# A change to a kernel

A Trainium2 kernel in raw Bass. Each change is traced through the code before it is run; then its result is given, and at the end why.

## The inputs

From the reference program:

~~~python
D_MODEL = 1024
BATCH = 1
SEQ = 256
DEPTH = 1
RET_HEADS = 8
RET_DK = 64
RET_DV = 128
RET_CHUNK = 128
ROPE_BASE = 10000.0
SB_HEADS = 8
SB_DH = 64
SB_BLOCK = 128
PEER_HEADS = 8
N_KEYS = 128
N_EXPERTS = N_KEYS * N_KEYS
PEER_TOPK = 16
PEER_DKEY = 256
PEER_CHUNK = 128
EPS = 1e-6
RET_QK = RET_HEADS * RET_DK
RET_V = RET_HEADS * RET_DV
SB_W = SB_HEADS * SB_DH
IN_SIZES = (RET_QK, RET_QK, RET_V, RET_V, SB_W, SB_W, SB_W, D_MODEL, D_MODEL)
IN_WIDTH = sum(IN_SIZES)
D_MIX = D_MODEL
ATTN_HEADS = 8
ATTN_HD = 64
ATTN_W = ATTN_HEADS * ATTN_HD
MOBA_BLOCK = 256
MOBA_TOPK = 3
Q_BLOCK = 128
REC_HEADS = 4
REC_DK = 128
REC_DV = 128
REC_W = REC_HEADS * REC_DK
REC_VW = REC_HEADS * REC_DV
REC_CHUNK = 64
PEER_NKEYS = 128
PEER_N = PEER_NKEYS * PEER_NKEYS
PEER_TOKEN_BLOCK = 128
NORM_EPS = 1e-6
IN_WIDTHS = [ATTN_W, ATTN_W, ATTN_W, REC_W, REC_W, REC_VW, REC_VW]
IN_COLS = sum(IN_WIDTHS)
IN_SPLITS = [int(c) for c in np.cumsum(IN_WIDTHS)[:-1]]
def setup_inputs(seed=0):
    out = dict(first_inputs(seed))
    for name, value in second_inputs(seed + 1).items():
        if name != "x":
            out[name + "_2"] = value
    return out
def setup_inputs(seed=0):
    import zlib
    import numpy as np
    out = dict(_drawn_inputs(seed))
    spreads = {}
    factors = {'ret_q_norm': 3.087,
     'ret_k_norm': 3.537,
     'ret_group_norm': 3.331,
     'sb_q_norm': 4.626,
     'sb_k_norm': 4.966,
     'rec_norm_g_2': 3.239,
     'norm2_g_2': 5.721}
    for name, (base, spread) in spreads.items():
        noise = np.random.default_rng([zlib.crc32(name.encode()), seed]).standard_normal(out[name].shape)
        drawn = base * np.exp(spread * noise) if base else spread * noise
        out[name] = __import__('jax').numpy.asarray(drawn.astype(out[name].dtype))
    for name, factor in factors.items():
        out[name] = (out[name] * factor).astype(out[name].dtype)
    return out
~~~

## The kernel

This version passes the check below. Parts that the changes do not touch are left out, as marked.

~~~python
from contextlib import ExitStack
import numpy as np
import concourse.bass as bass
from concourse import mybir
P = 128
F32 = mybir.dt.float32
F16 = mybir.dt.float16
F32R = mybir.dt.float32r
U32 = mybir.dt.uint32
ALU = mybir.AluOpType
ACT = mybir.ActivationFunctionType
AX = mybir.AxisListType
D = 1024
S = 256
TT = S // P
KC = D // P
EPS = 1e-6
HEADS = 8
HD = 64
RDV = 128
# ... lines 21 to 28 left out
IN1 = [("rq", 0, 512), ("rk", 512, 512), ("rv", 1024, 1024), ("sq", 3072, 512), ("sk", 3584, 512),
       ("sv", 4096, 512), ("rg", 2048, 1024), ("gb", 5632, 1024), ("ga", 4608, 1024)]
# ... lines 31 to 68 left out
NORM_GROUPS = (((0, 2),), ((0, 2),), ((0, 2),), ((0, 2),), ((0, 1), (1, 2)))
TURN_BANK = ((0, 1, 2, 3), (0, 1, 2, 3), (6, 7, 0, 2), (0, 1, 2, 3))
SCALE_BANK = (6, 7, 3, 7)
RAW_AT = 22528
# ... lines 73 to 80 stand in the diff
    for s in range(len(IN1_SLOTS)):
        if s == len(IN1_SLOTS) - 1:
            steps.append(("sb_split", 0))
        steps.append(("proj", s))
        for i in range(4):
            if s == HEADNORM[i]:
                steps.append(("headnorm", i))
            if s == HEADNORM[i] + (4 if i < 2 else 3):
# ... lines 89 to 108 stand in the diff
def schedule2():
    steps = []
    for s in range(len(IN2_SLOTS)):
        def pairs(late):
            return [h for h in range(PAIRS) if SCORES_AT[h] + late == s]
        level = s - LEVEL_AT[0] if s in LEVEL_AT else None
        if s == LEVEL_AT[-1] + 1:
            steps.append(("rec_level", 8))
        for h in pairs(1):
            steps.append(("m_norm", h))
        if level is not None:
            steps.append(("rec_factors", level + 1))
        if s == len(IN2_SLOTS) - 1:
            steps.append(("rec_norm", 0))
            steps.append(("proj_half", s))
            for h in pairs(2):
                steps.append(("m_values", h))
        steps.append(("proj", s))
        if s == 1:
            steps.append(("rec_prep", 0))
        if s == 2:
            steps.append(("rec_sums", 0))
        if s == 3:
            steps.append(("rec_decay", 1))
        if s < len(IN2_SLOTS) - 1:
            for h in pairs(2):
                steps.append(("m_values", h))
        if level is not None:
            steps.append(("rec_level", level))
            steps.append(("rec_take", level))
        if s == 12:
            steps.append(("rec_values", 0))
        for h in pairs(1):
            steps.append(("m_turn", h))
        for h in pairs(0):
            steps.append(("m_scores", h))
        if level is not None and level + 2 <= 8:
            steps.append(("rec_decay", level + 2))
    steps.append(("rec_gate", 0))
    return steps
def block_program(nc, weights, const1, const2, gains, keys_in, x, out):
    with ExitStack() as ctx:
        def sb(name, shape, dt=F32):
            return ctx.enter_context(nc.sbuf_tensor(name, shape, dt))
        def over_at(name, base, at, shape, dt=F32):
            return nc.alloc_sbuf_tensor_at(name, shape, dt, offset=offset_of[base] + at)
        def sem(name):
            return ctx.enter_context(nc.semaphore(name))
# ... lines 157 to 175 left out
        ps = ctx.enter_context(nc.psum_tensor("ps", [P, 8, 512], F32))
# ... lines 177 to 183 left out
        scale = scale_row.rearrange("p (t c) -> p t c", t=TT)
# ... lines 185 to 205 left out
        at = 0
        xs, at = carve(at, TT, D)
        raw1 = {}
        for n, _, w in IN1:
            raw1[n], at = carve(at, TT, w)
        tmpA, at = carve(at, TT, 512)
        tmpB_at = at
        tmpB, at = carve(at, TT, 512)
        headsT1 = {}
# ... lines 215 to 217 left out
        c1, at = carve(at, const1.shape[1])
        retm, at = carve(at, 2, 384)
        rety, _ = carve(TT * D, TT, HEADS, RDV)
        sbt_at = at
        sbt, at = carve(at, 2, 6, 384)
        keys1, at = carve(at, 2, NKEY)
# ... lines 224 to 226 left out
        sbT, _ = carve(start + 4 * TT * 512, HEADS // 2, S)
# ... lines 228 to 241 left out
        dmask = col(HEADS * 384).rearrange("p (h c) -> p h c", h=HEADS)
        tri = col(P)
        ones = col(P)
# ... lines 245 to 249 left out
        at = TT * D
# ... lines 251 to 256 left out
        c2, at = carve(at, const2.shape[1])
        ml, at = carve(at, 2, 384)
        mpT, at = carve(at, 2, 384)
        cum, at = carve(at, REC_H, TT, P)
        kk, at = carve(at, REC_H, TT, P)
        dlt, at = carve(at, REC_H, TT, P)
        qL, at = carve(at, REC_H, TT, P)
        kL, at = carve(at, REC_H, TT, P)
        qL2, _ = carve(0, REC_H, TT, P)
        kL2, _ = carve(REC_H * S, REC_H, TT, P)
        Ssum, at = carve(at, TT, REC_H, P)
        Sx, at = carve(at, REC_H, P)
        ry, at = carve(at, TT, REC_H, P)
        rt, at = carve(at, TT, REC_H, P)
# ... lines 271 to 316 left out
        dve_step = sem("dve_step")
# ... lines 318 to 339 left out
        hTc = sem("head_transposed_copied")
        rs_ready = sem("ret_scores_ready")
        rm_ready = sem("ret_masked_ready")
        rv_ready = sem("ret_values_ready")
        rv_copied = sem("ret_values_copied")
# ... lines 345 to 351 left out
        z_ready = sem("sb_scores_ready")
        ln_ready = sem("sb_log_ready")
        stay_ready = sem("sb_stay_ready")
        later_ready = sem("sb_later_ready")
        arg_ready = sem("sb_arg_ready")
        wexp_ready = sem("sb_exp_ready")
        w_ready = sem("sb_weights_ready")
        so_ready = sem("sb_out_ready")
        so_copied = sem("sb_out_copied")
# ... lines 361 to 395 left out
        for b in (1, 2):
            peer.append({n: sem(f"peer{b}_{n}") for n in (
# ... lines 398 to 403 left out
        def part(k, u):
            w = D // NORM_PARTS[k]
            return slice(u * w, (u + 1) * w)
        def bank(i, a=0, b=512):
            return ps[:, i, a:b]
# ... lines 409 to 419 stand in the diff
            def load(k, j):
                sp.dma_start(ring[:, j, :], weights[k * RING + j]).then_inc(slot_in[j], 16)
            def load_x(half):
                c = slice(half * 512, (half + 1) * 512)
# ... lines 424 to 449 left out
        def _(pool):
            def lows(first, end, places):
                with pool.Fori(first, end) as k:
                    for j in places:
                        pool.wait_ge(hi_ready[j], k + 1)
                        pool.tensor_tensor(wlo[:, j, :], ring[:, j, :], whi[:, j, :].bitcast(F32), ALU.subtract)\
                            .then_inc(lo_ready[j], 1)
            for j in range(2):
                pool.wait_ge(hi_ready[j], 1)
                pool.tensor_tensor(wlo[:, j, 512:], ring[:, j, 512:], whi[:, j, 512:].bitcast(F32), ALU.subtract)\
                    .then_inc(lo_ready[j], 1)
            for j in range(2, RING):
                pool.wait_ge(hi_ready[j], 1)
                pool.tensor_tensor(wlo[:, j, :], ring[:, j, :], whi[:, j, :].bitcast(F32), ALU.subtract)\
# ... lines 464 to 477 left out
        def _(pe):
# ... lines 479 to 602 left out
            def rows(h):
                return slice(HD * (h % 2), HD * (h % 2) + HD)
# ... lines 605 to 607 left out
                turns(2, 3)
            def out_unit(lhs, i, u, free, **how):
                def last_turned():
# ... lines 611 to 616 stand in the diff
                        if i == 0:
                            first_unit()
                        elif i < FIRST_GATE:
                            natural(H, HALVES * i, i, (proj_copied, i - 1) if i >= 2 else None)
                        else:
                            columns(H, HALVES * i, i, (proj_copied, i - 1) if i < FIRST_GATE + 2 else (gate_scaled, i - 1 - FIRST_GATE))
                    elif what == "scale":
                        pe.wait_ge(hready, 2)
                        scale_turns(0)
                    elif what == "headT":
                        name = ("rq", "rk", "sq", "sk")[i]
                        pe.wait_ge(hready, i + 1)
                        for r in range(2):
                            if i:
                                pe.wait_ge(hTc, 2 * i + r - 1)
# ... lines 632 to 638 stand in the diff
                        if i == 0:
# ... lines 640 to 690 stand in the diff
                    columns((sbhi, sblo), FIRST["sb"] + u, u, (gate_scaled, gates - 1 + u) if u < 2 else (ya_used, u - 1),
# ... lines 692 to 698 stand in the diff
                for u in range(4):
                    out_unit((mhi, mlo), 0, u, (o_used, u - 1) if u >= 2 else (ya_used, 7 + u),
                             left=None if u else (high_at(mix_hi, 0), left_at(LEFT["mix"])))
            base2 = FIRST_GATE
            def unit_taken(i):
                return col_copied if IN2_COLUMNS[i] else proj_copied, IN2_DONE[i] + (0 if IN2_COLUMNS[i] else base2)
            def pair_values(i):
# ... lines 706 to 709 left out
                for k, at, q in ((0, slice(0, S), slice(0, S)), (1, slice(S, S + P), slice(P, S))):
                    for h in range(2):
                        c = (2 * i + h) * HD
                        mm = pe.matmul(ps[rows(h), 1, q], raw2["va"][:, k, c:c + HD], mpT[:, h, at], start=k == 0, stop=k == 1,
                                       skip_group_check=True)
                mm.then_inc(m_out, 1)
            def attention2():
                for what, i in schedule2():
# ... lines 718 to 727 left out
                    elif what == "m_scores":
# ... lines 729 to 732 left out
                        for t in range(TT):
                            for h in range(2):
                                q, kT = colT["qa"][rows(h), i, :], colT["ka"][rows(h), i, :]
                                if t == 0:
                                    mm = pe.matmul(bank(PAIR_BANK + h, 0, P), q[:, 0:P], kT[:, 0:P], start=True, stop=True)
                                else:
                                    mm = pe.matmul(bank(PAIR_BANK + h, P, P + S), q[:, P:S], kT, start=True, stop=True)
# ... lines 740 to 804 left out
            def experts(b, keys):
# ... lines 806 to 826 left out
                for h in range(1, HEADS + 1):
# ... lines 828 to 835 left out
                    if h:
# ... lines 837 to 842 left out
                        for t in range(TT):
                            for c in range(2):
                                kT = keys[:, c if b == 0 else 2 * g + c, :]
# ... lines 846 to 860 left out
                def low_beside_tile(j, b):
                    for kc in range(KC):
                        c = slice(kc * P, (kc + 1) * P)
                        pe.matmul(bank(b), whi[:, j, c], hboth[:, :, kc, :], start=kc == 0, stop=False, skip_group_check=True)
                        mm = pe.matmul(bank(b, 0, S), wlo[:, j, c], hhi[:, kc, :], start=False, stop=kc == KC - 1,
                                       skip_group_check=True)
# ... lines 867 to 986 left out
        def _(eng):
            steps = [0]
            def settle(ins):
                steps[0] += 1
                ins.then_inc(act_step, 1)
                eng.wait_ge(act_step, steps[0])
# ... lines 993 to 1008 left out
            def highs_to(end):
                for m in range(split[0], end):
# ... lines 1011 to 1013 left out
                    eng.activation(whi[:, m % RING, :], ring[:, m % RING, :], ACT.Copy).then_inc(hi_ready[m % RING], 1)
                split[0] = end
            def turned(k):
                for b in range(4):
                    eng.wait_ge(ret_gated, 4 * k + b + 1)
                    eng.activation(hhi[:, 2 * b:2 * b + 2, :], bank(b).rearrange("p (j c) -> p j c", j=2), ACT.Copy)\
# ... lines 1020 to 1032 left out
            def rows(h):
                return slice(HD * (h % 2), HD * (h % 2) + HD)
# ... lines 1035 to 1038 left out
            def attention1():
                for what, i in schedule1():
                    if what == "proj":
# ... lines 1042 to 1047 left out
                        if name in squares1:
                            for t in range(TT):
                                eng.activation(squares1[name][:, t, off:off + SC], out[:, t, :], ACT.Square, scale=token_scale(t))\
                                   .then_inc(hsq, 1)
                        if i < FIRST_GATE:
                            eng.activation(raw1[name][:, 0, off:off + SC], out[:, 0, :], ACT.Copy, scale=token_scale(0))
                            eng.activation(raw1[name][:, 1, off:off + SC], out[:, 1, :], ACT.Copy, scale=token_scale(1))\
# ... lines 1055 to 1059 left out
                    elif what == "headnorm":
                        eng.wait_ge(hsum, i + 1)
                        eng.activation(stat[:, 7, :], stat[:, 5, :], ACT.Sqrt, bias=eps[:, 0:1], scale=1.0 / HD).then_inc(hstd, 1)
                    elif what == "headT":
                        name = ("rq", "rk", "sq", "sk")[i]
# ... lines 1065 to 1075 stand in the diff
                    elif what == "ret_norm" and i == 4:
                        eng.wait_ge(rg_var, 1)
# ... lines 1078 to 1096 stand in the diff
                highs_to(FIRST["sb"] + 2 + RING)
                turned(0)
                highs_to(FIRST["ret"] + RING)
                for b in range(4):
                    highs_to(FIRST["ret"] + HALVES * (b + 1) + RING)
                    eng.wait_ge(mix_ready, b + 1)
                    eng.activation(mhi[:, 2 * b:2 * b + 2, :], bank(b).rearrange("p (j c) -> p j c", j=2), ACT.Copy).then_inc(mix_hi, 1)
                residual_squares(0)
            def attention2():
                base = FIRST_GATE
                for what, i in schedule2():
                    if what == "proj_half":
                        highs_to(FIRST["in2"] + HALVES * i + 1 + RING)
                    elif what == "proj":
                        name, off = IN2_SLOTS[i]
                        if IN2_COLUMNS[i]:
# ... lines 1113 to 1117 left out
                            if name == "fr":
# ... lines 1119 to 1121 left out
                                for h in (2 * i, 2 * i + 1):
                                    f = colT["fr"][:, h, :]
                                    eng.activation(f, f, ACT.Identity, bias=lbs[:, 6, h:h + 1], scale=lbs[:, 7, h:h + 1])\
                                       .then_inc(fr_bound, 1)
                        else:
                            eng.wait_ge(slot_used, FIRST["in2"] + HALVES * (i + 1))
                            out, func = bank(4 + i % 2).rearrange("p (t c) -> p t c", t=2), FUNC.get(name, ACT.Copy)
                            eng.activation(raw2[name][:, 0, off:off + SC], out[:, 0, :], func, scale=token_scale(0))
                            eng.activation(raw2[name][:, 1, off:off + SC], out[:, 1, :], func, scale=token_scale(1))\
                               .then_inc(proj_copied, 1)
                            highs_to(FIRST["in2"] + HALVES * (i + 1) + RING)
                    elif what == "m_scores":
                        eng.wait_ge(m_max, i + 1)
                        for h in range(2):
                            for t in range(TT):
                                c = slice(0, P) if t == 0 else slice(P, P + S)
                                eng.activation(ml[:, h, c], ml[:, h, c], ACT.Exp, bias=mstat(h, 0, t),
                                               accum_out=mstat(h, 1, t)).then_inc(m_exp, 1)
                    elif what == "m_norm":
                        eng.wait_ge(m_rec, i + 1)
                        for h in range(2):
                            for t in range(TT):
                                c = slice(0, P) if t == 0 else slice(P, P + S)
                                eng.activation(ml[:, h, c], ml[:, h, c], ACT.Copy, scale=mstat(h, 2, t)).then_inc(m_prob, 1)
                    elif what == "m_turn":
# ... lines 1147 to 1149 left out
                        eng.activation(mpT, ps[:, 0:2, 0:384], ACT.Copy).then_inc(m_Tc, 1)
                    elif what == "m_values":
                        eng.wait_ge(m_out, i + 1)
                        eng.activation(chi[:, i, :], bank(1, 0, S), ACT.Copy).then_inc(c_hi, 1)
                    elif what == "rec_prep":
                        eng.wait_ge(fr_bound, REC_H)
                        eng.activation(dlt.rearrange("p h t c -> p (h t c)"), colT["fr"].rearrange("p h c -> p (h c)"),
                                       ACT.Ln).then_inc(g_log, 1)
                    elif what == "rec_decay":
                        eng.wait_ge(g_dlt, i)
                        if i < 8:
                            v, h = level(dlt, i)
                            eng.activation(v[:, :, h:], v[:, :, h:], ACT.Exp)
                            eng.activation(v[:, :, 0:h], v[:, :, 0:h], ACT.Exp, scale=-1.0).then_inc(g_exp, 1)
                        else:
                            eng.activation(dlt[:, :, 0, :], dlt[:, :, 0, :], ACT.Exp, scale=-1.0)
                            eng.activation(dlt[:, :, 1, :], cum[:, :, 1, :], ACT.Exp).then_inc(g_exp, 1)
                    elif what == "rec_level" and i == 8:
                        eng.wait_ge(g_s, TT * 8 + 1)
                        eng.activation(Sx.rearrange("p h c -> p (h c)"), bank(6), ACT.Copy).then_inc(g_sx, 1)
# ... lines 1170 to 1179 left out
                for b in range(2):
                    eng.wait_ge(t_ready, 4 + b + 1)
                    eng.activation(chi[:, 4 + 2 * b:6 + 2 * b, :], bank(6 + b).rearrange("p (j c) -> p j c", j=2),
                                   ACT.Copy).then_inc(t_copied, 1)
                highs_to(FIRST["out2"] + RING)
                residual_squares(1)
            def experts(b):
                n = peer[b]
                first_q, first_u, first_v = FIRST[f"q{b + 1}"], FIRST[f"u{b + 1}"], FIRST[f"v{b + 1}"]
                def high(m, j, k=0):
                    eng.wait_ge(slot_in[j], k * 16 + 16 * (m // RING + 1))
                    eng.wait_ge(slot_used, k * RING + (m - RING + 1))
                    eng.activation(whi[:, j, :], ring[:, j, :], ACT.Copy).then_inc(hi_ready[j], 1)
# ... lines 1193 to 1222 left out
                def take_low(k, j):
                    b = BESIDE_BANK[j // 2]
                    eng.activation(act[:, bass.ds(k * RING + j, 2), :], ps[:, b:b + 2, S:2 * S], ACT.Copy).then_inc(n["u_low"], 1)
# ... lines 1226 to 1241 left out
                def left(p, j):
                    eng.activation(shi[:, j, :, :], act[:, bass.ds(p * 2, 2), :], ACT.Copy).then_inc(n["shi_ready"], 1)
# ... lines 1244 to 1248 left out
                eng.activation(esel[:, :, 2, :, :].rearrange("p t h k -> p t (h k)"),
                               esel[:, :, 2, :, :].rearrange("p t h k -> p t (h k)"), ACT.Exp).then_inc(n["exp_ready"], 1)
# ... lines 1251 to 1283 left out
                if b == 0:
# ... lines 1285 to 1289 left out
                    eng.activation(lbs[:, 4:6, :], lbs[:, 2:4, :], ACT.Exp).then_inc(g_lbe, 1)
# ... lines 1291 to 1296 left out
            def first_right_half(j):
                eng.wait_ge(slot_in[j], 16)
                eng.activation(whi[:, j, 512:], ring[:, j, 512:], ACT.Copy).then_inc(hi_ready[j], 1)
# ... lines 1300 to 1344 left out
        def _(eng):
            steps = [0]
            def tick(ins):
                steps[0] += 1
                ins.then_inc(dve_step, 1)
            def settle(ins):
                tick(ins)
                eng.wait_ge(dve_step, steps[0])
# ... lines 1353 to 1356 left out
            def sums(k, g):
# ... lines 1358 to 1361 left out
                eng.tensor_scalar(stat[:, 1, a:b], stat[:, 1, a:b], 1.0 / D, EPS, ALU.mult, ALU.add).then_inc(nvar, 1)
# ... lines 1363 to 1366 left out
            def raw_low(k, b, lo, hi):
                eng.wait_ge(n_hi, KC * k + 2 * b + 2)
                for c in (2 * b, 2 * b + 1):
                    j = c % 2
                    last = eng.scalar_tensor_tensor(lo[:, c, :], bank(TURN_BANK[k][b], j * S, (j + 1) * S), gcol[:, k, c:c + 1],
                                                    hi[:, c, :].bitcast(F32), ALU.mult, ALU.subtract)
                last.then_inc(left_ready, 1)
            def scale_rows(k):
                eng.wait_ge(nrec, NORM_AT[k] + 1)
                eng.tensor_copy(scale, stat[:, 3, 0:TT].unsqueeze(2).to_broadcast([P, TT, P])).then_inc(nscale, 1)
            def take_scale(k):
                eng.wait_ge(nR, k + 1)
                settle(eng.tensor_copy(scale_row, bank(SCALE_BANK[k], 0, S)))
# ... lines 1380 to 1386 left out
            def normed_lows(i):
                for b in range(4):
                    c = slice(2 * b, 2 * b + 2)
                    eng.wait_ge(xh_ready, 4 * i + b + 1)
                    eng.tensor_tensor(hlo[:, c, :], turned(b), hhi[:, c, :].bitcast(F32), ALU.subtract).then_inc(xl_ready, 1)
            def rest(b, src, hi=hhi, lo=hlo):
                c = slice(2 * b, 2 * b + 2)
                eng.tensor_tensor(lo[:, c, :], src, hi[:, c, :].bitcast(F32), ALU.subtract).then_inc(left_ready, 1)
            def rows(h):
                return slice(HD * (h % 2), HD * (h % 2) + HD)
            def turned(i):
                return bank(i).rearrange("p (j c) -> p j c", j=2)
            def over(ap, n):
                return ap.unsqueeze(2).to_broadcast([P, ap.shape[1], n])
            def attention1():
                eng.wait_ge(left_ready, LEFT["in1"] + 4)
                for k in range(2):
                    tick(eng.tensor_tensor(rope_gain[:, k], rope[:, :, 2 * k:2 * k + 2, :],
                                           hgain[:, k:k + 1, :].unsqueeze(2).to_broadcast([P, TT, 2, HD]), ALU.mult))
                tick(eng.tensor_scalar(head_gain[:, 0], hgain[:, 2, :], HD ** -0.5, None, ALU.mult))
                tick(eng.tensor_copy(head_gain[:, 1], hgain[:, 3, :]))
# ... lines 1408 to 1411 left out
                R = scale_row.unsqueeze(1).to_broadcast([P, 2, S])
                for what, i in schedule1():
# ... lines 1414 to 1416 left out
                        eng.tensor_tensor(gateT[name][:, off // P:off // P + 2, :], bank(4 + i % 2).rearrange("p (j t) -> p j t", j=2),
                                          R, ALU.mult).then_inc(gate_scaled, 1)
                        if i in DVE_SPLITS:
                            high_copy(HALVES * i + 1 + RING)
# ... lines 1421 to 1427 stand in the diff
                        high_copy(HALVES * i + 1 + RING)
                    elif what == "headnorm":
                        name = ("rq", "rk", "sq", "sk")[i]
                        X = tiles(raw1[name])
# ... lines 1432 to 1434 left out
                        eng.tensor_reduce(stat[:, 5, :], tiles(squares1[name]), AX.X, ALU.add).then_inc(hsum, 1)
                        eng.wait_ge(hstd, i + 1)
                        settle(eng.reciprocal(head_scale, stat[:, 7, :]))
                        eng.wait_ge(proj_copied, HEADNORM[i] + 1)
                        settle(eng.tensor_tensor(X, X, over(head_scale, HD), ALU.mult))
                        if i < 2:
                            X4, A4 = (v.rearrange("p (t h) c -> p t h c", t=TT) for v in (X, tiles(tmpA)))
                            cs, sn = (rope_gain[:, i, :, k:k + 1, :].to_broadcast([P, TT, HEADS, HD]) for k in range(2))
                            for t in range(TT):
                                tick(eng.tensor_tensor(turned_sin[t], X4[:, t], sn[:, t], ALU.mult))
                            settle(eng.tensor_tensor(A4, X4, cs, ALU.mult))
                            H2 = HD // 2
                            for t in range(TT):
                                x, a, s = X4[:, t], A4[:, t], turned_sin[t]
                                tick(eng.tensor_tensor(x[:, :, 0:H2], a[:, :, 0:H2], s[:, :, H2:HD], ALU.subtract))
                                last = eng.tensor_tensor(x[:, :, H2:HD], a[:, :, H2:HD], s[:, :, 0:H2], ALU.add)
                                if t == 0:
                                    tick(last)
                        else:
                            last = eng.tensor_tensor(X, X, head_gain[:, i - 2:i - 1, :].to_broadcast([P, 16, HD]), ALU.mult)
# ... lines 1455 to 1468 stand in the diff
                            eng.wait_ge(dve_step, steps[0])
                            tick(eng.tensor_tensor(Y, Y, over(stat[:, 5, :], RDV), ALU.subtract))
                        elif i == 2:
                            eng.wait_ge(dve_step, steps[0])
                            tick(eng.tensor_tensor(A, Y, Y, ALU.mult))
                        elif i == 3:
                            eng.wait_ge(dve_step, steps[0])
                            settle(eng.tensor_reduce(stat[:, 4, :], A, AX.X, ALU.add))
                            eng.tensor_scalar(stat[:, 5, :], stat[:, 4, :], 1.0 / RDV, EPS, ALU.mult, ALU.add)\
                               .then_inc(rg_var, 1)
                        elif i == 5:
                            eng.wait_ge(rg_std, 1)
# ... lines 1481 to 1505 stand in the diff
                    for c in (2 * b, 2 * b + 1):
                        x = bank(b, c % 2 * S, (c % 2 + 1) * S)
                        last = eng.scalar_tensor_tensor(x, x, ret_gain[:, c:c + 1], gateT["rg"][:, c, :], ALU.mult, ALU.mult)
                    last.then_inc(ret_gated, 1)
# ... lines 1510 to 1532 left out
                for u in range(4):
                    c = slice(2 * u, 2 * u + 2)
# ... lines 1535 to 1537 left out
                    eng.tensor_tensor(turned(u), turned(u), mixed[:, c, :], ALU.add).then_inc(mix_ready, 1)
# ... lines 1539 to 1542 left out
            def residual(i):
                k = 2 * i + 1
                for u in range(4):
                    if u:
                        raw_low(k, u - 1, rlo, rhi)
                    c = slice(u * SC, (u + 1) * SC)
                    eng.wait_ge(slot_used, FIRST[f"out{i + 1}"] + HALVES * (u + 1))
                    eng.tensor_tensor(xres[:, :, c], xres[:, :, c], bank(4 + u % 2).rearrange("p (t c) -> p t c", t=TT),
                                      ALU.add).then_inc(o_used, 1)
# ... lines 1552 to 1557 left out
            def attention2():
                base = FIRST_GATE
                R = scale_row.unsqueeze(1).to_broadcast([P, 2, S])
                for what, i in schedule2():
# ... lines 1562 to 1568 left out
                    elif what == "m_values":
                        eng.wait_ge(c_hi, i + 1)
                        eng.tensor_tensor(clo[:, i, :], bank(1, 0, S), chi[:, i, :].bitcast(F32), ALU.subtract).then_inc(m_outc, 1)
# ... lines 1572 to 1582 left out
                    elif what == "rec_prep":
                        f = colT["fr"]
                        eng.wait_ge(fr_bound, REC_H)
                        eng.tensor_scalar(kk.rearrange("p h t c -> p (h t c)"), f.rearrange("p h c -> p (h c)"), -1.0, 1.0,
                                          ALU.mult, ALU.add).then_inc(g_f, 1)
# ... lines 1588 to 1625 left out
                    elif what == "rec_values":
                        eng.wait_ge(g_sq, TT)
                        eng.tensor_reduce(stat[:, 5, 0:8], rt.rearrange("p t h c -> p (t h) c"), AX.X, ALU.add).then_inc(g_sum, 1)
# ... lines 1629 to 1660 left out
            def experts(b):
# ... lines 1662 to 1711 left out
                eng.tensor_tensor(bank(5, S, 2 * S), bank(5, 0, S), ghi, ALU.subtract).then_inc(n["rows_ready"], 1)
# ... lines 1713 to 1727 left out
                def add_low(k, q):
# ... lines 1729 to 1731 left out
                    eng.tensor_tensor(a, ps[:, b:b + 2, 0:S], a, ALU.add).then_inc(n["u_added"], 1)
# ... lines 1733 to 1775 left out
                if b == 0:
# ... lines 1777 to 1780 left out
                    eng.tensor_tensor(lbs[:, 3, :], lbl[:, 1, :], lbs[:, 0, :], ALU.subtract).then_inc(g_lbm, 1)
# ... lines 1782 to 1787 left out
                    eng.tensor_scalar(lbs[:, 7, :], lbs[:, 6, :], -1.0, 1.0, ALU.mult, ALU.add).then_inc(g_lb, 1)
# ... lines 1789 to 1843 left out
def shape_constants():
# ... lines 1845 to 1860 left out
    tri = (np.arange(P)[:, None] > np.arange(P)[None, :]).astype(f)
# ... lines 1862 to 1920 left out
~~~

## The check

Each version is built for the chip and then run in the instruction-level simulator with its race detector on. The run must end, and the outputs must be finite and agree with the reference within bounds. A version can fail by a data race, a semaphore race, a deadlock, NaN or inf, wrong values, a read of memory that it has not written, or a refusal by the build. The simulator fills memory that was never written with NaN and refuses most reads of bytes that still belong to an earlier tile.

## Change 1, to the kernel above

~~~diff
--- before.py
+++ after.py
@@ -73,8 +73,11 @@
 NORM_AT = [sum(len(g) for g in NORM_GROUPS[:k]) for k in range(5)]
 ACT_SQUARES = (2, 4, 4, 4, 4)
 SQUARES_AT = [sum(ACT_SQUARES[:k]) for k in range(5)]
+PAIRS = HEADS // 2
 HEADNORM = (1, 3, 9, 11)
 DVE_SPLITS = range(14, 23)
+RET_SCORES_AT = (8, 10, 12, 14)
+SB_SCORES_AT = (15, 17, 19, 21)
 RET_NORM_AT = (17, 18, 19, 20, 23, 24)
 def schedule1():
     steps = []
@@ -89,20 +92,19 @@
                 steps.append(("headT", i))
         if s == 8:
             steps.append(("scale", 0))
-        if 8 <= s < 8 + HEADS:
-            steps.append(("ret_scores", s - 8))
-        if 9 <= s < 9 + HEADS:
-            steps.append(("ret_values", s - 9))
-        if 15 <= s < 15 + HEADS:
-            steps.append(("sb_scores", s - 15))
-        if 16 <= s < 16 + HEADS:
-            steps.append(("sb_later", s - 16))
-        if 17 <= s < 17 + HEADS:
-            steps.append(("sb_values", s - 17))
+        if s in RET_SCORES_AT:
+            steps.append(("ret_scores", RET_SCORES_AT.index(s)))
+        if s - 1 in RET_SCORES_AT:
+            steps.append(("ret_values", RET_SCORES_AT.index(s - 1)))
+        if s - 2 in SB_SCORES_AT:
+            steps.append(("sb_values", SB_SCORES_AT.index(s - 2)))
+        if s in SB_SCORES_AT:
+            steps.append(("sb_scores", SB_SCORES_AT.index(s)))
+        if s - 1 in SB_SCORES_AT:
+            steps.append(("sb_later", SB_SCORES_AT.index(s - 1)))
         if s in RET_NORM_AT:
             steps.append(("ret_norm", RET_NORM_AT.index(s)))
     return steps
-PAIRS = HEADS // 2
 SCORES_AT = (6, 7, 9, 11)
 PAIR_BANK = 2
 LEVEL_AT = (4, 5, 6, 7, 8, 9, 10, 11)
@@ -409,11 +411,13 @@
         def row(w, at):
             return ps[:, 4 + w // 2, bass.ds((w % 2) * S + at, TOK)]
         rope_gain = bank(0).rearrange("p (i t k c) -> p i t k c", i=2, t=TT, k=2)
-        head_gain = bank(2, 0, 2 * HD).rearrange("p (i c) -> p i c", i=2)
-        head_scale = bank(2, 2 * HD, 2 * HD + 16)
+        head_gain = bank(1, 0, 2 * HD).rearrange("p (i c) -> p i c", i=2)
+        head_scale = bank(1, 2 * HD, 2 * HD + 16)
         turned_sin = [bank(i).rearrange("p (h c) -> p h c", c=HD) for i in (3, 6)]
         strict_ps = bank(7, 0, 384)
-        Z_BANK = (0, 3)
+        strict_pair = strict_ps.unsqueeze(1).to_broadcast([P, 2, 384])
+        Z_BANK = (2, 3)
+        z_pair = ps[:, 2:4, 0:384]
         LEFT = {"in1": 0, "ret": 4, "mix": 8, "q1": 12, "in2": 16, "cat": 20, "q2": 22}
         @block.sync
         def _(sp):
@@ -611,6 +615,15 @@
                     pe.wait_ge(o_used, 4 * i + u)
                     turns(2 * i + 1, u - 1)
                 natural(lhs, FIRST[f"out{i + 1}"] + HALVES * u, u, free, between=last_turned if u else None, **how)
+            def pair_scores(query, key, i):
+                for k in range(TT):
+                    for h in range(2):
+                        q, kT = headsT1[query][rows(h), i, :], headsT1[key][rows(h), i, :]
+                        if k == 0:
+                            mm = pe.matmul(bank(Z_BANK[h], 0, S), kT[:, 0:P], q, start=True, stop=True)
+                        else:
+                            mm = pe.matmul(bank(Z_BANK[h], S, S + P), kT[:, P:S], q[:, P:S], start=True, stop=True)
+                return mm
             def attention1():
                 for what, i in schedule1():
                     if what == "proj":
@@ -632,7 +645,7 @@
                             for j in range(2):
                                 for t in range(TT):
                                     c = (2 * r + j) * P
-                                    mm = pe.transpose(bank((7, 1)[r], j * S + t * P, j * S + (t + 1) * P),
+                                    mm = pe.transpose(bank((7, 0)[r], j * S + t * P, j * S + (t + 1) * P),
                                                       raw1[name][:, t, c:c + P], ident[:, :])
                             mm.then_inc(hTr, 1)
                     elif what == "ret_scores":
@@ -640,51 +653,51 @@
                             pe.wait_ge(hTc, 4)
                         else:
                             pe.wait_ge(rm_ready, i)
-                        q, kT = headsT1["rq"][rows(i), i // 2, :], headsT1["rk"][rows(i), i // 2, :]
-                        pe.matmul(bank(3, 0, S), kT[:, 0:P], q, start=True, stop=True)
-                        pe.matmul(bank(3, S, S + P), kT[:, P:S], q[:, P:S], start=True, stop=True).then_inc(rs_ready, 1)
+                        pair_scores("rq", "rk", i).then_inc(rs_ready, 1)
                     elif what == "ret_values":
                         pe.wait_ge(rm_ready, i + 1)
                         if i == 0:
                             pe.wait_ge(proj_copied, 8)
                         else:
                             pe.wait_ge(rv_copied, i)
-                        m, v = retm[:, i % 2, :], raw1["rv"][:, :, i * RDV:(i + 1) * RDV]
-                        pe.matmul(bank(6, 0, P), m[:, 0:P], v[:, 0, :], start=True, stop=True)
-                        pe.matmul(bank(6, P, 2 * P), m[:, P:S], v[:, 0, :], start=True, stop=False)
-                        pe.matmul(bank(6, P, 2 * P), m[:, S:S + P], v[:, 1, :], start=False, stop=True)\
-                          .then_inc(rv_ready, 1)
+                        for h in range(2):
+                            m, v = retm[:, h, :], raw1["rv"][:, :, (2 * i + h) * RDV:(2 * i + h + 1) * RDV]
+                            o = h * S
+                            pe.matmul(bank(6, o, o + P), m[:, 0:P], v[:, 0, :], start=True, stop=True)
+                            pe.matmul(bank(6, o + P, o + 2 * P), m[:, P:S], v[:, 0, :], start=True, stop=False)
+                            mm = pe.matmul(bank(6, o + P, o + 2 * P), m[:, S:S + P], v[:, 1, :], start=False, stop=True)
+                        mm.then_inc(rv_ready, 1)
                     elif what == "sb_scores":
                         if i == 0:
                             pe.wait_ge(hTc, 8)
-                        elif i >= 2:
-                            pe.wait_ge(stay_ready, i - 1)
-                        q, kT = headsT1["sq"][rows(i), i // 2, :], headsT1["sk"][rows(i), i // 2, :]
-                        z = Z_BANK[i % 2]
-                        pe.matmul(bank(z, 0, S), kT[:, 0:P], q, start=True, stop=True)
-                        pe.matmul(bank(z, S, S + P), kT[:, P:S], q[:, P:S], start=True, stop=True).then_inc(z_ready, 1)
+                        else:
+                            pe.wait_ge(stay_ready, i)
+                        pair_scores("sq", "sk", i).then_inc(z_ready, 1)
                     elif what == "sb_later":
                         pe.wait_ge(stay_ready, i + 1)
                         if i:
                             pe.wait_ge(arg_ready, i)
                         else:
                             pe.wait_ge(const_in, N_CONST)
-                        ls = sbt[:, i % 2, 0, :]
-                        pe.matmul(bank(1, 0, S), tri, ls[:, 0:S], start=True, stop=False, skip_group_check=True)
-                        pe.matmul(bank(1, P, S), ones, ls[:, S:S + P], start=False, stop=True, skip_group_check=True)
-                        pe.matmul(bank(1, S, S + P), tri, ls[:, S:S + P], start=True, stop=True,
-                                  skip_group_check=True).then_inc(later_ready, 1)
+                        for h in range(2):
+                            ls = sbt[:, h, 0, :]
+                            pe.matmul(bank(h, 0, S), tri, ls[:, 0:S], start=True, stop=False, skip_group_check=True)
+                            pe.matmul(bank(h, P, S), ones, ls[:, S:S + P], start=False, stop=True, skip_group_check=True)
+                            mm = pe.matmul(bank(h, S, S + P), tri, ls[:, S:S + P], start=True, stop=True, skip_group_check=True)
+                        mm.then_inc(later_ready, 1)
                     elif what == "sb_values":
                         pe.wait_ge(w_ready, i + 1)
                         if i == 0:
                             pe.wait_ge(proj_copied, 14)
-                        if i >= 2:
-                            pe.wait_ge(so_copied, i - 1)
-                        w, v = sbt[:, i % 2, 5, :], raw1["sv"][:, :, i * HD:(i + 1) * HD]
-                        pe.matmul(ps[rows(i), 2, 0:S], v[:, 0, :], w[:, 0:S], start=True, stop=False,
-                                  skip_group_check=True)
-                        pe.matmul(ps[rows(i), 2, P:S], v[:, 1, :], w[:, S:S + P], start=False, stop=True,
-                                  skip_group_check=True).then_inc(so_ready, 1)
+                            pe.wait_ge(rv_copied, PAIRS)
+                        else:
+                            pe.wait_ge(so_copied, i)
+                        for k, at, q in ((0, slice(0, S), slice(0, S)), (1, slice(S, S + P), slice(P, S))):
+                            for h in range(2):
+                                c = (2 * i + h) * HD
+                                mm = pe.matmul(ps[rows(h), 6, q], raw1["sv"][:, k, c:c + HD], sbt[:, h, 5, at], start=k == 0,
+                                               stop=k == 1, skip_group_check=True)
+                        mm.then_inc(so_ready, 1)
                 pe.wait_ge(sb_left, 1)
                 gates = len(IN1_SLOTS) - FIRST_GATE
                 for u in range(4):
@@ -692,7 +705,7 @@
                             parts=(0,), halves=1)
                     if u == 1:
                         pe.wait_ge(rg_ready, 1)
-                        pe.wait_ge(so_copied, HEADS)
+                        pe.wait_ge(so_copied, PAIRS)
                         turn16(lambda t, c: rety[:, t, c, :], 0)
                 for u in range(4):
                     columns(H, FIRST["ret"] + HALVES * u, u, (ya_used, u + 3), left=None if u else (high_at(t_copied, 0), left_at(LEFT["ret"])))
@@ -1065,11 +1078,11 @@
                         for r in range(2):
                             eng.wait_ge(hTr, 2 * i + r + 1)
                             eng.activation(headsT1[name][:, 2 * r:2 * r + 2, :],
-                                           bank((7, 1)[r]).rearrange("p (j c) -> p j c", j=2), ACT.Copy).then_inc(hTc, 1)
+                                           bank((7, 0)[r]).rearrange("p (j c) -> p j c", j=2), ACT.Copy).then_inc(hTc, 1)
                     elif what == "ret_values":
                         eng.wait_ge(rv_ready, i + 1)
-                        eng.activation(rety[:, :, i, :], bank(6, 0, S).rearrange("p (t c) -> p t c", t=TT), ACT.Copy)\
-                           .then_inc(rv_copied, 1)
+                        eng.activation(rety[:, :, 2 * i:2 * i + 2, :].rearrange("p t h c -> p h t c"),
+                                       bank(6).rearrange("p (h t c) -> p h t c", h=2, t=TT), ACT.Copy).then_inc(rv_copied, 1)
                     elif what == "ret_norm" and i == 5:
                         eng.wait_ge(gate_scaled, 4)
                         eng.activation(gateT["rg"], gateT["rg"], ACT.Silu).then_inc(rg_opened, 1)
@@ -1078,19 +1091,17 @@
                         eng.activation(stat[:, 4, :], stat[:, 5, :], ACT.Sqrt).then_inc(rg_std, 1)
                     elif what == "sb_scores":
                         eng.wait_ge(z_ready, i + 1)
-                        if i >= 2:
-                            eng.wait_ge(w_ready, i - 1)
-                        b = sbt[:, i % 2, :, :]
-                        settle(eng.activation(b[:, 2, :], bank(Z_BANK[i % 2], 0, 384), ACT.Abs))
-                        settle(eng.activation(b[:, 3, :], b[:, 2, :], ACT.Exp, scale=-1.0))
-                        eng.activation(b[:, 4, :], b[:, 3, :], ACT.Ln, bias=1.0).then_inc(ln_ready, 1)
+                        if i:
+                            eng.wait_ge(w_ready, i)
+                        settle(eng.activation(sbt[:, :, 2, :], z_pair, ACT.Abs))
+                        settle(eng.activation(sbt[:, :, 3, :], sbt[:, :, 2, :], ACT.Exp, scale=-1.0))
+                        eng.activation(sbt[:, :, 4, :], sbt[:, :, 3, :], ACT.Ln, bias=1.0).then_inc(ln_ready, 1)
                     elif what == "sb_later":
                         eng.wait_ge(arg_ready, i + 1)
-                        b = sbt[:, i % 2, :, :]
-                        eng.activation(b[:, 3, :], b[:, 2, :], ACT.Exp).then_inc(wexp_ready, 1)
+                        eng.activation(sbt[:, :, 3, :], sbt[:, :, 2, :], ACT.Exp).then_inc(wexp_ready, 1)
                     elif what == "sb_values":
                         eng.wait_ge(so_ready, i + 1)
-                        eng.activation(sbT[rows(i), i // 2, :], ps[rows(i), 2, 0:S], ACT.Copy).then_inc(so_copied, 1)
+                        eng.activation(sbT[:, i, :], bank(6, 0, S), ACT.Copy).then_inc(so_copied, 1)
                     elif what == "sb_split":
                         open_gate("gb", 8, gb_opened)
                 open_gate("ga", 12, ga_opened)
@@ -1421,7 +1432,7 @@
                     elif what == "scale":
                         take_scale(0)
                     elif what == "sb_split":
-                        eng.wait_ge(so_copied, HEADS)
+                        eng.wait_ge(so_copied, PAIRS)
                         settle(eng.tensor_copy(sbhi[:, :, :], sbT))
                         eng.tensor_tensor(sblo[:, :, :], sbT, sbhi[:, :, :].bitcast(F32), ALU.subtract).then_inc(sb_left, 1)
                     elif what == "proj" and i in DVE_SPLITS:
@@ -1455,14 +1466,14 @@
                         last.then_inc(hready, 1)
                     elif what == "ret_scores":
                         eng.wait_ge(rs_ready, i + 1)
-                        if i >= 2:
-                            eng.wait_ge(rv_ready, i - 1)
-                        eng.tensor_tensor(retm[:, i % 2, :], bank(3, 0, 384), dmask[:, i, :], ALU.mult).then_inc(rm_ready, 1)
+                        if i:
+                            eng.wait_ge(rv_ready, i)
+                        eng.tensor_tensor(retm, z_pair, dmask[:, 2 * i:2 * i + 2, :], ALU.mult).then_inc(rm_ready, 1)
                     elif what == "ret_norm":
                         Y = rety.rearrange("p t h c -> p (t h) c")
                         A = xs.rearrange("p t (h c) -> p (t h) c", c=RDV)
                         if i == 0:
-                            eng.wait_ge(rv_copied, HEADS)
+                            eng.wait_ge(rv_copied, PAIRS)
                             settle(eng.tensor_reduce(stat[:, 4, :], Y, AX.X, ALU.add))
                             tick(eng.tensor_scalar(stat[:, 5, :], stat[:, 4, :], 1.0 / RDV, None, ALU.mult))
                         elif i == 1:
@@ -1481,25 +1492,22 @@
                             settle(eng.reciprocal(stat[:, 5, :], stat[:, 4, :]))
                             eng.tensor_tensor(Y, Y, over(stat[:, 5, :], RDV), ALU.mult).then_inc(rg_ready, 1)
                     elif what == "sb_scores":
-                        b = sbt[:, i % 2, :, :]
-                        z = bank(Z_BANK[i % 2], 0, 384)
                         if i == 0:
                             eng.wait_ge(hTc, 8)
                             tick(eng.tensor_copy(strict_ps, strict))
                         eng.wait_ge(ln_ready, i + 1)
                         eng.wait_ge(dve_step, steps[0])
-                        settle(eng.scalar_tensor_tensor(b[:, 0, :], z, 0.0, b[:, 4, :], ALU.max, ALU.add))
-                        tick(eng.scalar_tensor_tensor(b[:, 1, :], z, 0.0, b[:, 4, :], ALU.min, ALU.subtract))
-                        eng.tensor_tensor(b[:, 0, :], b[:, 0, :], strict_ps, ALU.mult).then_inc(stay_ready, 1)
+                        settle(eng.scalar_tensor_tensor(sbt[:, :, 0, :], z_pair, 0.0, sbt[:, :, 4, :], ALU.max, ALU.add))
+                        tick(eng.scalar_tensor_tensor(sbt[:, :, 1, :], z_pair, 0.0, sbt[:, :, 4, :], ALU.min, ALU.subtract))
+                        eng.tensor_tensor(sbt[:, :, 0, :], sbt[:, :, 0, :], strict_pair, ALU.mult).then_inc(stay_ready, 1)
                     elif what == "sb_later":
-                        b = sbt[:, i % 2, :, :]
                         eng.wait_ge(later_ready, i + 1)
                         eng.wait_ge(dve_step, steps[0])
-                        eng.tensor_tensor(b[:, 2, :], b[:, 1, :], bank(1, 0, 384), ALU.subtract).then_inc(arg_ready, 1)
-                        if i >= 2:
-                            eng.wait_ge(so_ready, i - 1)
+                        eng.tensor_tensor(sbt[:, :, 2, :], sbt[:, :, 1, :], ps[:, 0:2, 0:384], ALU.subtract).then_inc(arg_ready, 1)
+                        if i:
+                            eng.wait_ge(so_ready, i)
                         eng.wait_ge(wexp_ready, i + 1)
-                        eng.tensor_tensor(b[:, 5, :], b[:, 3, :], strict_ps, ALU.mult).then_inc(w_ready, 1)
+                        eng.tensor_tensor(sbt[:, :, 5, :], sbt[:, :, 3, :], strict_pair, ALU.mult).then_inc(w_ready, 1)
                 eng.wait_ge(gb_opened, 1)
                 def gated(b):
                     eng.wait_ge(t_ready, b + 1)
~~~

### Trace

1. The diff, hunk by hunk.
- Schedule: `PAIRS` moves up. `RET_SCORES_AT = (8, 10, 12, 14)` and `SB_SCORES_AT = (15, 17, 19, 21)` replace eight per-head steps with four per-pair steps, and `sb_values` now comes before `sb_scores` in a slot.
- PSUM names: `head_gain` and `head_scale` go from bank 2 to bank 1. `Z_BANK` goes from (0, 3) to (2, 3). `z_pair` and `strict_pair` are new.
- PE: `pair_scores` is new and writes banks 2 and 3. `headT` writes banks `(7, 0)[r]` instead of `(7, 1)[r]`. `ret_values` fills all of bank 6, `sb_later` writes banks 0 and 1, and `sb_values` writes bank 6. Waits are recounted per pair.
- ACT: `headT` reads banks (7, 0). `rety`, `sbt` and `sbT` are handled per pair.
- DVE: `retm`, `sbt`, `strict_pair` and the waits on `rv_ready`, `so_ready` and `rv_copied` go per pair.

2. Schedule by hand. There are 26 slots of 256 columns (6656 / 256). `ret_scores` 0 to 3 stand at s = 8, 10, 12, 14 and `ret_values` at 9, 11, 13, 15. `sb_scores` stand at 15, 17, 19, 21, `sb_later` at 16, 18, 20, 22 and `sb_values` at 17, 19, 21, 23. `sb_split` at s = 25 waits `so_copied` 4, which arrives at 23. `ret_norm` 0 at s = 17 waits `rv_copied` 4, produced at 15. No count exceeds its increments.

3. Retention loop.
- First trip: PE waits `hTc` 4, writes banks 2 and 3, and raises `rs_ready` to 1. DVE multiplies `z_pair` by `dmask[:, 0:2, :]`, both [128, 2, 384], into `retm` and raises `rm_ready`.
- PE `ret_values` 0 waits `rm_ready` 1 and `proj_copied` 8 (2 + 2 + 4 slots for rq, rk and rv) and writes bank 6. DVE ran `take_scale`, which reads bank 6, at s = 8 before `ret_scores`, and settled it. `rm_ready` 1 therefore covers that read.
- Middle trip, i = 2: PE waits `rm_ready` 2 before reusing banks 2 and 3, and DVE waits `rv_ready` 2 before overwriting `retm`.
- Last trip, i = 3: heads 6 and 7, with `rety` slice 6:8.
The accumulation groups in bank 6 are issued one after another on disjoint columns. The group start at `o + P` clears bits of finished columns only, and its second matmul follows directly. Sums stay correct.

4. Stick-breaking loop.
- i = 0: `sb_scores` writes banks 2 and 3 after PE itself waited `rm_ready` 4 in `ret_values` 3, earlier in slot 15. ACT reads `z_pair` and raises `ln_ready`. DVE reads it afterwards and raises `stay_ready`. `sb_later` writes banks 0 and 1 after that.
- i = 1: ACT waits `w_ready` 1 before overwriting plane 2. DVE's earlier wait on `later_ready` 1 covers PE's reads of plane 0. PE waits `arg_ready` 1 before banks 0 and 1 are rewritten, and DVE waits `so_ready` 1 before plane 5 is.
- i = 3 runs the same way up to `so_copied` 4.
Could the swapped `sb_values` and `sb_scores` make a cycle? At s = 17 PE waits `w_ready` 1, which DVE raises at s = 16 after ACT's `wexp_ready` 1. Both producers precede the s = 17 steps on their queues, so none forms.

5. Legality.
- Is there a second PSUM input in any DVE operation? `z_pair` pairs with `sbt` or `dmask`, `strict_pair` pairs with `sbt`, and `ps[:, 0:2, 0:384]` pairs with `sbt`. The Trainium skill's PSUM page allows one PSUM tensor input, and each has one.
- `pair_scores` has the heads on partitions 0 to 63 and 64 to 127, which are different row tiles. They write banks 2 and 3 respectively, so the row-tile collision does not arise.
- In `sb_values` both heads share bank 6 but occupy different quadrants, and bits are cleared per bank and quadrant. Each h keeps its own k = 0, k = 1 group.
- The `rety` copy is [128, 2, 2, 128] on both sides.

6. Moved `head_gain` and `head_scale`, bank 1. They are read by DVE through headnorm 3 at s = 11. The next PE writer of bank 1 is `sb_later` at s = 16, after `stay_ready` 1, which DVE raises later in its order. The move itself is covered.

7. Moved `headT`, bank 0. `rope_gain = bank(0)` fills all 512 columns (2 × 2 × 2 × 64). It is written by DVE at the start and read in headnorm 0 and headnorm 1: `rope_gain[:, i, ...]` feeds both the sine products and `A4`. `HEADNORM = (1, 3, 9, 11)`, so headnorm 1 is at s = 3. `headT` 0 comes at 1 + 4 = 5 and `headT` 1 at 3 + 4 = 7. Does anything hold `headT` 0 until headnorm 1 has read bank 0?
- PE at i = 0: `pe.wait_ge(hready, i + 1)`, that is `hready` ≥ 1. The wait on `hTc` sits under `if i:`, so there is none. r = 0 writes bank 7 and r = 1 writes bank 0.
- DVE raises `hready` to 1 at the end of headnorm 0 and to 2 at the end of headnorm 1. The reads of `rope_gain[:, 1]` lie between the two.
The direct wait does not cover the reads.

8. An indirect order is the remaining hope. Before `headT` 0, PE runs proj 5 with `natural(..., (proj_copied, i - 1))`, so it needs `proj_copied` ≥ 4: slots 0 to 3 copied by ACT. On ACT the copy of slot 3 precedes headnorm 1's Sqrt. On DVE headnorm 1 itself does `eng.wait_ge(proj_copied, HEADNORM[i] + 1)`, the same value 4, and only then multiplies X and reads `rope_gain`. Both engines thus wait for the same increment, which does not order one after the other.
Even `proj_copied` 5 would only follow the Sqrt, which needs `hsum` 2, raised by DVE before its rope reads. The low halves come from Pool, which waits on `hi_ready`. The highs for slot 5 come from ACT, and ACT's waits in this stretch reach DVE at most through `hsum`. The proj lines at 1042 to 1047 and 1055 to 1059 and the body of `natural` are left out, but no printed semaphore tells PE that headnorm 1's bank 0 reads are over. The first one that does is `hready` 2, met in `headT` 1 at s = 7.

9. What the access does. PE transposes of rq columns 256 to 511 write bank 0 on all partitions while DVE may still have its cosine and sine products on bank 0 ahead. The Trainium skill says engines are ordered only by semaphores, and that a TensorE write and a VectorE read in one bank and quadrant can collide. In time, PE has slots 4 and 5 to work through, so DVE may well finish first and the values may come out right. That is timing, not order. Before the change, r = 1 wrote bank 1, which held nothing at that point.

10. `headT` 1 to 3 on bank 0: `hready` 2 and above cover `rope_gain`. The `hTc` waits cover ACT's evacuation, and `hTc` 8 precedes `sb_later`. Those are ordered.

11. Weighing. The pair loops, operands and counts hold. The one fault is `headT` 0, r = 1, writing bank 0 under `hready` ≥ 1 while headnorm 1 reads `rope_gain` there. The forecast is a reported data race on PSUM bank 0 between PE and DVE. The residual doubt is a left-out wait, or a detector that sees only accesses overlapping in time.

Verdict before the run: it fails with a data race (chance of passing: 15 in 100).

### Result

The version failed with a data race.

~~~text
PsumBankConflict: PSUM bank conflict (core 0): PE WRITE(ps) and the earlier DVE READ(ps) both use PSUM bank 0, partitions 0-31, and nothing orders them: the earlier instruction is DVE instruction #39 and engine PE is only synchronized with DVE instructions through #33.
Prior Instruction I-8359 : DVE TensorTensor out=[dt.float32@act_set+15360:[[32768, 128], [1, 1024]]] in=[dt.float32@act_set+3072:[[32768, 128], [1, 1024]], dt.float32@ps_set+256:[[4096, 128], [128, 2], [0, 8], [1, 64]]] op=AluOpType.mult  update:S[dve_step]++1
Current Instruction I-589 :  PE Matmult out=[dt.float32@ps_set:[[4096, 128], [1, 128]]] in=[dt.float32@ident_set:[[128, 128], [1, 128]], dt.float32@act_set+2304:[[32768, 128], [1, 128]]] start_tensor_calc=True stop_tensor_calc=True is_transpose=True tile_size=(128, 128) tile_position=(0, 0) 
~~~

## Trying a fix

Step 7 of the trace names this fault. DVE #39 reads `ps_set+256`, the start of `rope_gain[:, 1]`, in headnorm 1's cosine product; PE writes `ps_set` from `act_set+2304`, rq column 256, in `headT` 0. PE knows DVE only through #33, so `headT` 0 needs `hready` 2.

~~~diff
--- before.py
+++ after.py
@@ -639,5 +639,5 @@
                     elif what == "headT":
                         name = ("rq", "rk", "sq", "sk")[i]
-                        pe.wait_ge(hready, i + 1)
+                        pe.wait_ge(hready, max(i + 1, 2))
                         for r in range(2):
                             if i:
~~~

`hready` 2 comes after both rope products of headnorm 1, so every read of `rope_gain` is over before bank 0 is rewritten. Later `headT` steps keep their counts. The wait stands in slot 5, while headnorm 1 needs only `proj_copied` 4 and ACT's square root from slot 3, so no cycle appears. The remaining risk is a fault in the later pair loops, which the first report hid; their printed waits look complete. Chance of passing: 82 in 100.

The patched version passed the check.

The pass confirms that `hready` 2 orders the read and the write; the patched version was not run on a chip. The patch cures the fault but gives up overlap: `headT` 0's bank 7 round now waits for headnorm 1 too. By the printed lines, holding only r = 1 of `headT` 0, or sending that one round alone to bank 2, which is free until `ret_scores` 0, should also do; neither was run. The forecast's "needs only" is too narrow: `eng.tensor_reduce(stat[:, 5, :], tiles(squares1[name]), AX.X, ALU.add)` also needs ACT's squares.

## Why change 1 failed

The rule, from the message: two engines that use one PSUM bank and the same partitions need an order. In the earlier kernel r = 1 wrote bank 1, where none of these constants lay.

A chip would be exposed too: the Trainium skill's PSUM page says it does not arbitrate, and the transposes would also overwrite the gains if they came first. Whether the two meet in time is not run.

The trace in hindsight. Steps 7 and 8 decided it, and they hold. Step 8 leaned partly on left-out lines (the proj body and `natural`); "PE is only synchronized with DVE instructions through #33" settles that no hidden wait covers the read. It also settles the doubt in step 11, whether the detector needs accesses that overlap in time: it reported the pair because "nothing orders them". Step 9's guess that DVE may well finish first fits the message, which calls the DVE read the earlier one; whether the values of the failing version come out right is not shown. The patched version passed, so this report hid no second fault that the check finds: the pair loops of steps 3 and 4 passed the check as the change wrote them.

To carry over. When a change moves a scratch write into another PSUM bank, list the accesses that other engines make to that bank on the same 32-partition groups. Check that waits, direct or through other engines, order each of them against the write, and that the last read of what already lives there comes first. A wait for the producer of the writer's own input need not cover them.
